# A change to a kernel

A Trainium2 kernel in Tile. Each change is traced through the code before it is run; then its result is given, and at the end why.

## The inputs

From the reference program:

~~~python
D_MODEL = 1024
BATCH = 1
SEQ = 512
DEPTH = 1
HEAD_DIM = 64
MIX_WIDTH = D_MODEL
NSA_WIDTH = MIX_WIDTH // 2
DSA_WIDTH = MIX_WIDTH - NSA_WIDTH
NSA_HEADS = NSA_WIDTH // HEAD_DIM
NSA_KV_HEADS = 2
NSA_KV_W = NSA_KV_HEADS * HEAD_DIM
DSA_HEADS = DSA_WIDTH // HEAD_DIM
DSA_KV_HEADS = 2
DSA_KV_W = DSA_KV_HEADS * HEAD_DIM
IDX_HEADS = 4
IDX_DIM = 64
CMP_BLOCK = 32
CMP_STRIDE = 16
CMP_HIDDEN = 256
SEL_BLOCK = 64
SEL_TOPN = 16
WINDOW = 512
DSA_TOPK_MAX = 256
ROPE_THETA = 10000.0
EPS = 1e-6
Q_BLOCK = 128
SEL_Q_BLOCK = 64
NEG = -1e30
FORCE = 1e6
ATTN_SCALE = HEAD_DIM ** -0.5
IN_WIDTHS = (NSA_WIDTH, NSA_KV_W, NSA_KV_W, NSA_KV_W, NSA_KV_W, NSA_KV_W, NSA_KV_W,
             3 * NSA_HEADS, NSA_WIDTH,
             DSA_WIDTH, DSA_KV_W, DSA_KV_W, IDX_HEADS * IDX_DIM, IDX_DIM, IDX_HEADS, DSA_WIDTH)
IN_COLS = sum(IN_WIDTHS)
DEPTH_2 = 2
LRU_WIDTH = D_MODEL
LRU_BLOCKS = 8
LRU_BLOCK_W = LRU_WIDTH // LRU_BLOCKS
CONV_W = 4
LRU_C = 8.0
MLA_HEADS = 8
def setup_inputs(seed=0):
    out = dict(first_inputs(seed))
    for name, value in second_inputs(seed + 1).items():
        if name != "x":
            out[name + "_2"] = value
    return out
def setup_inputs(seed=0):
    import zlib
    import numpy as np
    out = dict(_drawn_inputs(seed))
    spreads = {}
    factors = {'norm_gain': 8.0,
     'nsa_q_gain': 8.0,
     'nsa_kc_gain': 31.504,
     'nsa_ks_gain': 8.0,
     'nsa_kw_gain': 8.0,
     'cmp_pe_k': 8.0,
     'cmp_k_b1': 29.639,
     'cmp_pe_v': 12.041,
     'cmp_v_b1': 64.0,
     'dsa_q_gain': 8.0,
     'dsa_k_gain': 8.0,
     'conv_b_2': 200.0,
     'lru_ba_2': 200.0,
     'lru_bx_2': 200.0,
     'q_norm_g_2': 64.0,
     'kv_norm_g_2': 64.0,
     'final_norm_g_2': 143.72,
     'b_ada_2': 7.228,
     'conv_w_2': 7.153,
     'lru_wa_2': 64.0,
     'lru_wx_2': 22.332,
     'lru_a_param_2': 64.0,
     'w_ffn_in_2': 8.0,
     'w_ffn_out_2': 8.0}
    for name, (base, spread) in spreads.items():
        noise = np.random.default_rng([zlib.crc32(name.encode()), seed]).standard_normal(out[name].shape)
        drawn = base * np.exp(spread * noise) if base else spread * noise
        out[name] = __import__('jax').numpy.asarray(drawn.astype(out[name].dtype))
    for name, factor in factors.items():
        out[name] = (out[name] * factor).astype(out[name].dtype)
    return out
~~~

## The kernel

This version passes the check below. Parts that the changes do not touch are left out, as marked.

~~~python
from contextlib import ExitStack
import concourse.bass as bass
import concourse.tile as tile
from concourse import mybir
from concourse._compat import with_exitstack
F32 = mybir.dt.float32
F32R = mybir.dt.float32r
BF16 = mybir.dt.bfloat16
I32 = mybir.dt.int32
AF = mybir.ActivationFunctionType
ALU = mybir.AluOpType
AX = mybir.AxisListType
S = 512
NT = 4
D = 1024
KD = 8
NEG = -1e30
# ... lines 18 to 20 left out
KF = FF // 128
SEGS = [(0, 8), (8, 8), (16, 6)]
L2 = 2
VW = 67
MH = 8
FB = 10
AB = 2
# ... lines 28 to 33 left out
PI_HALF = 1.5707963267948966
# ... lines 35 to 38 left out
def hybrid_kernel(ctx: ExitStack, tc: tile.TileContext, a: dict, out: bass.AP):
    nc = tc.nc
    PSUM = bass.MemoryType.PSUM
    const = ctx.enter_context(tc.tile_pool(name="const", bufs=1))
    wpool = ctx.enter_context(tc.tile_pool(name="wpool", bufs=1))
    psp = ctx.enter_context(tc.tile_pool(name="psp", bufs=1, space=PSUM))
    NB = {"mm": 2, "s": 3, "pt": 2, "o": 1}
    class HP:
        def __init__(self, pool, counts):
            self.pool, self.counts = pool, counts
        def tile(self, shape, dt, tag, name, bufs=None):
            return self.pool.tile(shape, dt, tag=tag, name=name, bufs=bufs or self.counts[tag])
    pS = HP(ctx.enter_context(tc.tile_pool(name="pS", bufs=1)), {"sq": 2})
    def bank(tag):
        return psp.tile([128, 512], F32, tag=tag, name=tag, bufs=NB[tag])
    uid = [0]
    def name(s):
        uid[0] += 1
        return f"{s}{uid[0]}"
    def act(o, i, f=AF.Copy, **kw):
        nc.scalar.activation(o, i, f, **kw)
    def tt(o, x, y, op, e=None):
        (e or nc.vector).tensor_tensor(o, x, y, op)
    def sub_l(o, x, h):
        nc.vector.tensor_tensor(o, x, h.bitcast(F32), ALU.subtract)
    def split_s(h, l, x, s_):
        act(h, x, scale=s_)
        nc.vector.scalar_tensor_tensor(l, x, s_, h.bitcast(F32), ALU.mult, ALU.subtract)
    def split(h, l, x):
        act(h, x)
        sub_l(l, x, h)
    eng = {"wl": nc.vector}
    def wsplit(src, n, keep=False):
        raw = wpool.tile([128, 1024], F32, tag="raw", name=name("raw"), bufs=3)
        h = wpool.tile([128, 1024], F32R, tag="wh", name=name("wh"), bufs=3)
        l = wpool.tile([128, 1024], F32R, tag="wl", name=name("wl"), bufs=3)
        with tc.high_priority(offset=600):
            nc.sync.dma_start(raw[:, :n], src)
            act(h[:, :n], raw[:, :n])
            tt(l[:, :n], raw[:, :n], h[:, :n].bitcast(F32), ALU.subtract, eng["wl"])
        return (h, l, raw) if keep else (h, l)
    def urgent():
        return tc.high_priority(offset=100000)
    def wraw(src, n):
        raw = wpool.tile([128, 1024], F32, tag="raw", name=name("raw"), bufs=3)
        nc.sync.dma_start(raw[:, :n], src)
        return raw
    def drain(gen):
        for _ in gen:
            pass
# ... lines 89 to 91 left out
    def mm(o, l, r, start, stop):
        nc.tensor.matmul(o, l, r, start=start, stop=stop)
    ident = const.tile([128, 128], F32, name="ident")
    ident_b = const.tile([128, 128], BF16, name="ident_b")
# ... lines 96 to 98 left out
    small = const
    pwr = const.tile([128, 32], F32, name="pwr")
    nc.vector.memset(pwr, 0.5)
    act(pwr, pwr, scale=-1.0)
# ... lines 103 to 105 left out
    class Norm:
        def __init__(self):
            self.n = 0
        def add(self, x_kt):
            if self.n == 0:
                sq = self.acc = pX.tile([128, S], F32, name="sa")
            else:
                sq = pS.tile([128, S], F32, "sq", name("sq"))
            act(sq, x_kt, AF.Square)
            if self.n:
                tt(self.acc, self.acc, sq, ALU.add)
            self.n += 1
    def proj_T(hs, wh, wl, ps, c0=0, k0=0, k1=None, width=128, kstride=128, n=None):
        n = n or len(hs)
        first = last = True
        for k in range(k0, n if k1 is None else k1):
            h, l = hs[k]
            o = k * kstride + c0
            ah, al = wh[:, o:o + width], wl[:, o:o + width]
            mm(ps, ah, h, first and k == 0, False)
            mm(ps, ah, l, False, False)
            mm(ps, al, h, False, last and k == n - 1)
# ... lines 128 to 142 left out
    def proj_T_steps(hs, wh, wl, ps):
        for k in range(len(hs)):
            proj_T(hs, wh, wl, ps, k0=k, k1=k + 1)
            yield
# ... lines 147 to 151 left out
    mods, parts = [], [const.tile([128, 48, 2], F32, name="part")] * 2
    for l in range(L2):
        mods.append(const.tile([128, 48], F32, name=f"mod{l}"))
# ... lines 155 to 157 left out
                w = wpool.tile([128, 512], F32, tag="ada", name=name("ada"), bufs=AB)
# ... lines 159 to 165 left out
    DV, GP = nc.vector, nc.gpsimd
    procs = []
    def go(gen):
        p = [gen, 0]
        procs.append(p)
        step(p)
        return p
# ... lines 173 to 178 left out
        for _ in range(n):
# ... lines 180 to 184 left out
    def pe(ns):
        clock[0] += ns
        while clock[0] >= TICK:
            clock[0] -= TICK
            tick()
    def finish(p):
        while p in procs:
            step(p)
    plan = []
    loaded, ready, count = {}, {}, [0, 0, 0]
    def load_chunk():
        i = count[0]
        if i < len(plan):
            key, l, o, n, _ = plan[i]
            raw = wpool.tile([128, 1024], F32, tag="raw", name=name("raw"), bufs=3)
            nc.sync.dma_start(raw[:, :n], (a[key] if l is None else a[key][l])[:, o:o + n])
            loaded[i] = raw
            count[0] += 1
    def split_chunk(i):
        n, e = plan[i][3:]
        raw = loaded.pop(i)
# ... lines 206 to 208 left out
        h = wpool.tile([128, 1024], F32R, tag="wh", name=name("wh"), bufs=3)
        lo = wpool.tile([128, 1024], F32R, tag="wl", name=name("wl"), bufs=3)
# ... lines 211 to 213 left out
        if ahead[0] == 1 and e is GP:
            for c in (0, 512):
                p_ = slice(c, min(c + 512, n))
# ... lines 217 to 220 left out
    splitting = []
    ahead = [2]
    def run_ahead(i):
        yield 1
        while count[1] <= min(i + ahead[0], len(plan) - 1):
            k = count[1]
            count[1] += 1
            yield from split_chunk(k)
        if count[0] <= i + 3:
            load_chunk()
    def take(key, l, o, n):
# ... lines 232 to 238 left out
        while count[1] <= i:
            count[1] += 1
            finish(go(split_chunk(count[1] - 1)))
        splitting.append(go(run_ahead(i)))
        count[2] += 1
        return ready.pop(i)
    def later(n, gen):
        yield n
        yield from gen
    def w_dense(hs, w, ps, k0=0, k1=None, n=KD, need=None):
        for k in range(k0, n if k1 is None else k1):
            if need:
                need(k)
            proj_T(hs, w[0], w[1], ps, k0=k, k1=k + 1, n=n)
            tick()
    b1 = ctx.enter_context(ExitStack())
    pB = b1.enter_context(tc.tile_pool(name="pB", bufs=1, reuse_waits="tile"))
# ... lines 256 to 262 stand in the diff
    KAh = pB.tile([128, 6, S], F32R, name="KAh")
    KAl = pB.tile([128, 6, S], F32R, name="KAl")
    VA = pB.tile([128, NT, 3, 2, 2, 64], F32R, name="VA")
    rbx = pB.tile([128, S], F32, name="rbx")
    ngain = const.tile([128, 8], F32, name="ngain")
    rsx = pP.tile([128, NT], F32, name="rsx")
    CG = pP.tile([128, 5, NT, 64], F32, name="CG")
    SG = pP.tile([128, 5, NT, 64], F32, name="SG")
    def load_x():
        xs = []
        for hf in range(2):
            z_ = B.tile([128, 4, S], F32, "Z", name("x0"))
            for k in range(4):
                kt = hf * 4 + k
                nc.sync.dma_start(z_[:, k, :], a["xT"][:, kt * S:(kt + 1) * S])
                xs.append(z_[:, k, :])
                yield xs
    W1 = a["w1"]
    off = {}
    o_ = 0
    for nm_, w_ in (("E", 348), ("C", 384), ("A", 512), ("Dv", 384), ("kv", 256), ("Bq", 512), ("z", 1024)):
        off[nm_] = o_
        o_ += w_ * 8
    WD = {"E": 348, "C": 384, "A": 512, "Dv": 384, "Bq": 512}
    def plan1(o, n, e=None):
        plan.append(("w1", None, o, n, e or DV))
    def plan_n(key, cw=None, es=(DV, GP, DV, GP)):
        C = WD[key]
        for c in range(4):
            plan1(off[key] + c * 2 * C, 2 * C, es[c])
            if cw is not None:
                plan.append(("cw1", cw, c * 1024, 1024, None))
    plan_n("E")
    plan1(off["kv"], 1024, GP)
    plan_n("C", 0)
    plan1(off["kv"] + 1024, 1024, GP)
    plan_n("A", 1, (GP, GP, GP, GP))
    plan_n("Bq", None, (GP, GP, GP, GP))
# ... lines 301 to 306 stand in the diff
    load_chunk()
    next(xs0)
    next(xs0)
    load_chunk()
    next(xs0)
    next(xs0)
    load_chunk()
    for _ in xs0:
        pass
    nc.sync.dma_start(ident, a["cst"][:, 0:128])
# ... lines 317 to 328 left out
    cmpmask = cst[:, 0:128].rearrange("p (t c) -> p t c", t=NT)
    valid = cst[:, 128:132]
# ... lines 331 to 337 left out
    hs = []
    sax = P.tile([128, S], F32, "cp", name("sax"))
    def x_parts(k):
        h = H.tile([128, S], F32R, "H", name("hh"))
        l_ = H.tile([128, S], F32R, "H", name("hl"))
# ... lines 343 to 345 left out
    def x_square(k):
# ... lines 347 to 349 left out
        sq = P.tile([128, S], F32, "cp", name("sq"))
# ... lines 351 to 376 left out
    gates = pB.tile([128, NT, 24], F32, name="gates")
    wis = pB.tile([128, NT, 4], F32, name="wis")
    def dense_N(key, before=None, beside=None):
        C = WD[key]
# ... lines 381 to 387 left out
        for c in range(4):
# ... lines 389 to 391 left out
            for t in range(NT):
                ts = slice(t * 128, (t + 1) * 128)
# ... lines 394 to 414 left out
        ps = bank("pt")
        ts = slice(t * 128, (t + 1) * 128)
# ... lines 417 to 419 left out
        def fin():
            yield
            src = ps[:, :n * 128].rearrange("p (k q) -> p k q", k=n)
            halves = [(slice(e * 64, e * 64 + 64), slice(64 - e * 64, 128 - e * 64), dst[:, e:2 * n:2, ts])
                      for e in range(2)]
            for m, o_, d in halves:
                act(d[m], src[m])
            for m, o_, d in halves:
                sub_l(d[o_], src[m], d[m])
        go(fin())
    def to_k(dh, dl, R, t, n):
        ps = bank("pt")
        ts = slice(t * 128, (t + 1) * 128)
# ... lines 433 to 435 left out
        def fin():
            yield
            src = ps[:, :n * 128].rearrange("p (k q) -> p k q", k=n)
            act(dh[:, :, ts], src)
            sub_l(dl[:, :, ts], src, dh[:, :, ts])
        go(fin())
    QIK = H.tile([128, 8, S], F32R, "Q", name("QIK"))
    QN = H.tile([128, 8, S], F32R, "Q", name("QN"))
    KIh, KIl = QIK[:, 4, :], QIK[:, 5, :]
    QI = [QIK[:, h, :] for h in range(4)]
# ... lines 446 to 484 left out
                    r_ = pS.tile([128, 512], F32, "sq", name("rel"))
# ... lines 486 to 491 left out
    masks = {}
# ... lines 493 to 508 left out
    KK = [(KAh[:, h, :], KAl[:, h, :]) for h in range(6)]
# ... lines 510 to 565 left out
    VV = [VA[:, :, h // 2, h % 2] for h in range(6)]
# ... lines 567 to 573 left out
    KCh = pB.tile([128, 2, 32], F32R, name="KCh")
    KCl = pB.tile([128, 2, 32], F32R, name="KCl")
    VC = pB.tile([32, 2, 2, 64], F32R, name="VC")
# ... lines 577 to 582 left out
        ps = bank("s")
# ... lines 584 to 598 left out
        box = []
# ... lines 600 to 613 left out
    def cmp_end(s, ps):
# ... lines 615 to 624 left out
        if s == 0:
            k3 = kc[:31, 0:128].rearrange("p (g d) -> p g d", g=2)
            sq = kc[:31, 128:256].rearrange("p (g d) -> p g d", g=2)
# ... lines 628 to 641 left out
            tp = bank("pt")
# ... lines 643 to 653 left out
    ahead[0] = 1
# ... lines 655 to 678 left out
    ahead[0] = 2
    go(settled(cE, post_E))
    k0 = kv_tile(0)
    cC = dense_N("C", beside=cmp_step(0, k0))
    go(settled(cC, post_C))
    k1 = kv_tile(1)
    cA = dense_N("A", beside=cmp_step(1, k1))
    go(settled(cA, lambda c_: post_q(c_, 0, 0, QN)))
    cB = dense_N("Bq")
    QD = H.tile([128, 8, S], F32R, "Q", name("QD"))
    go(settled(cB, lambda c_: post_q(c_, 4, 1, QD)))
    go(settled(dense_N("Dv"), post_V))
    zt = [B.tile([128, 4, S], F32, "Z", name("z")) for _ in range(2)]
    def z_out(n, r, ps):
        yield
        z_ = zt[n][:, r, :]
        tt(z_, ps, rbx, ALU.mult)
        yield
        act(z_, z_, AF.Silu)
    for r in range(4):
        w = take("w1", None, off["z"] + r * 1024, 1024)
        ps = bank("mm")
        w_dense(hs, w, ps)
        go(z_out(0, r, ps))
# ... lines 703 to 890 stand in the diff
    isres = pp.tile([128, S], F32, name="isres")
# ... lines 892 to 897 stand in the diff
        u = rp.tile([128, 40], F32, name=name("spt"))
        ap_ = v
# ... lines 900 to 909 stand in the diff
        nc.vector.tensor_scalar(e, ap_, -1.0, 0.0, ALU.mult, ALU.max)
# ... lines 911 to 919 stand in the diff
        posr = rp.tile([128, S], I32, name="posr")
        nc.sync.dma_start(posr, bass.AP(tensor=a["posr"].tensor, offset=a["posr"].offset, ap=[[0, 128], [1, S]]))
        invf = rp.tile([128, 32], F32, name="invf")
        nc.sync.dma_start(invf, a["invf"])
# ... lines 924 to 932 stand in the diff
        kk = rp.tile([128, NT, 32], F32, name="kk")
        tt(ang, posf[:, :, None].to_broadcast([128, NT, 32]), invf[:, None, :].to_broadcast([128, NT, 32]), ALU.mult)
        nc.vector.tensor_scalar(kk, ang, INV_2PI, MAGIC, ALU.mult, ALU.add)
        nc.vector.tensor_scalar(kk, kk, MAGIC, None, ALU.subtract)
# ... lines 937 to 1033 stand in the diff
        new()
        yield
        sq = pS.tile([128, S], F32, "sq", name("sq"))
        if m == 0:
            st["acc"] = sq = Lp.tile([128, S], F32, "F", name("sa"))
        act(sq, x[m], AF.Square)
        if gain is not None:
            h, l_ = (Lp.tile([128, S], F32R, "R", name("xg")) for _ in range(2))
            act(h, x[m], scale=gain[:, m:m + 1])
            st["xg"].append((h, l_))
        yield
        if m:
            tt(st["acc"], st["acc"], sq, ALU.add)
        if gain is not None:
            nc.vector.scalar_tensor_tensor(l_, x[m], gain[:, m:m + 1], h.bitcast(F32), ALU.mult, ALU.subtract)
    def rms(acc):
# ... lines 1050 to 1061 left out
    def enter(st, gain, shift, weights):
        hs, first, box = [], [], {"n": 0}
# ... lines 1064 to 1102 left out
        xg = st["xg"]
# ... lines 1104 to 1117 left out
        ahead[0] = 2
# ... lines 1119 to 1135 left out
        hs, first, need = enter(st, sc1, mod, [w_in(0), w_in(1)])
        gw = {}
        def small_w(key, hf):
            raw = wpool.tile([128, 512], F32, tag="ada", name=name("gw"), bufs=AB)
# ... lines 1140 to 1160 left out
            sq = pS.tile([128, S], F32, "sq", name("sq"))
# ... lines 1162 to 1218 left out
            def fin():
                yield
                res = []
                for ps, b0 in pair_:
                    r_ = Lp.tile([128, S], F32, "F", name("ri"))
                    act(r_, ps, AF.Sigmoid, bias=vec[:, b0 + m:b0 + m + 1])
                    res.append(r_)
                ris[m] = res
                yield
                tt(res[1], res[1], xc, ALU.mult, nc.gpsimd)
# ... lines 1229 to 1231 left out
            def fin(ps):
                ga = gas[m] = Lp.tile([128, S], F32, "F", name("ga"))
                yield
                act(ga, ps, AF.Sigmoid)
            w_tile(8 + m, fin)
        def gate_b(m, beside=None):
            def fin(ps):
                g_ = gb[m] = Lp.tile([128, S], F32, "G", name("gb"))
                raw_gb.append(g_)
                yield
                act(g_, ps)
# ... lines 1243 to 1253 left out
                sq = sqs[m] = pS.tile([128, S], F32, "sq", name("a2"))
# ... lines 1255 to 1296 left out
            def fin():
                yield
                if g is None:
                    act(h, ps)
                    yield 2
                    sub_l(l_, ps, h)
                else:
                    act(h, ps, AF.Identity, scale=g)
                    yield 2
                    nc.vector.scalar_tensor_tensor(l_, ps, g, h.bitcast(F32), ALU.mult, ALU.subtract)
# ... lines 1307 to 1314 left out
        st = {"xg": [], "last": []}
        for p_ in range(4):
# ... lines 1317 to 1345 left out
        for _ in att:
            pass
        hs, first, need = enter(st, sc1[:, 8:16], mod[:, 24:32], [("ffi", l, k * 1024, 1024) for k in range(2)])
        if l == 0:
            pa = go(later(24, ada_steps(1, 0, 48, 4)))
        st = {"xg": [], "last": []}
        nxt = None
        for c0, n in SEGS:
# ... lines 1354 to 1401 left out
        pend = []
        def use():
            w, j, hf = pend.pop(0)
            nc.vector.scalar_tensor_tensor(w, w, 1.0, c_bc[:, hf * 512:(hf + 1) * 512], ALU.mult, ALU.mult,
                                           accum_out=parts[l][:, j, hf:hf + 1])
# ... lines 1407 to 1409 left out
                    w = wpool.tile([128, 512], F32, tag="ada", name=name("ada"), bufs=AB)
# ... lines 1411 to 1420 left out
        for hf in range(2):
# ... lines 1422 to 1425 left out
        wh, wl, _ = take("uqr", l, 0, 1024)
# ... lines 1427 to 1432 left out
            tmp = pS.tile([128, S], F32, "sq", name("rt"))
# ... lines 1434 to 1452 left out
    def mla(l, cq, ckv, kph, kpl, qr, gb, ys, sig_b, st, sc1, scale_f):
        hw, VS, QR, QK, PT, PS, due = {}, {}, {}, {}, {}, {}, {}
# ... lines 1455 to 1464 left out
            def fin():
                yield
                vh = Lp.tile([128, S], F32R, "R", name("vh"))
                vl = Lp.tile([128, S], F32R, "R", name("vl"))
                act(vh, ps)
                yield
                sub_l(vl, ps, vh)
                VS[hp].append((vh, vl))
# ... lines 1473 to 1527 left out
                sm = small.tile([128, 4], F32, tag="st", name=name("st"), bufs=12)
# ... lines 1529 to 1538 left out
        def turn2(hd, t):
# ... lines 1540 to 1550 left out
            def fin():
                src = tp[:, :(t + 1) * 128].rearrange("p (k q) -> p k q", q=128)
                act(h[:, :t + 1, ts], src)
                yield
                sub_l(l_[:, :t + 1, ts], src, h[:, :t + 1, ts])
            pe(107 * (t + 1))
            go(fin())
        def pv_head(hd):
# ... lines 1559 to 1569 left out
            def fin():
                last = hd == MH - 1
# ... lines 1572 to 1589 left out
        ahead[0] = 1
        yy = {}
        def wo2(m):
# ... lines 1593 to 1595 left out
        for i in range(n):
            hd, k = divmod(i, 4)
            last = hd + 1 == MH
# ... lines 1599 to 1621 left out
        w_dense(yy, w0, p0, 4, 5)
        turn2(*seq[n - 1])
        w_dense(yy, w0, p0, 5, 6)
        w1 = wo2(1)
        p1 = bank("mm")
        w_dense(yy, w1, p1, 0, 2)
        pv_head(MH - 1)
        w_dense(yy, w1, p1, 2, 7)
        w_dense(yy, w0, p0, 6)
        for m in range(KD):
            if m == 1:
                w_dense(yy, w1, p1, 7)
            elif m:
                p0 = bank("mm")
                w_dense(yy, wo2(m), p0)
# ... lines 1637 to 1643 stand in the diff
        finish(p)
    for rb in rms(st["acc"]):
        pass
    for kt in range(KD):
        o_ = Lp.tile([128, S], F32, "F", name("fo"))
        nc.vector.scalar_tensor_tensor(o_, x[kt], fgain[:, kt:kt + 1], rb, ALU.mult, ALU.mult)
        nc.sync.dma_start(out[kt * 128:(kt + 1) * 128, :], o_)
def _pack(w, cols, kt0=0, kt1=None):
    K = w.shape[0] // 128
    w = w.reshape(K, 128, w.shape[1])[kt0:kt1]
    w = w[:, :, cols]
    return w.transpose(1, 0, 2).reshape(128, -1)
def _layout(inp):
# ... lines 1657 to 1662 left out
    ident = np.eye(128, dtype=f)
    mask = np.where(ar(128)[None, :] <= ar(128)[:, None], f(0), f(NEG)).astype(f)
    inv1 = np.power(10000.0, -(ar(32, dtype=np.float64) / 32)).astype(f)
    def tab(pos):
        ang = (pos.astype(f)[:, None] * inv1[None, :]).astype(f).astype(np.float64)
# ... lines 1668 to 1688 left out
    E = np.concatenate([ar(2584, 2840), ar(2840, 2904), ar(2904, 2908), ar(1280, 1304)])
    C = np.concatenate([ar(768, 896), ar(1024, 1152), ar(2328, 2456)])
    Dv = np.concatenate([ar(896, 1024), ar(1152, 1280), ar(2456, 2584)])
    perm = [np.concatenate([ar(64) + (gg * 4 + r) * 64 for gg in range(2)]) for r in range(4)]
    parts = [_pack(w, E), _pack(w, C), _pack(w, ar(512)), _pack(w, Dv),
# ... lines 1694 to 1717 left out
    w2, vec, lwa, lwx, uqr, uqk, wo2, ffi, ffo = ([] for _ in range(9))
    for l in range(L2):
        w = g["w_in_2"][l]
        p_ = [_pack(w, ar(1024, 1472))]
# ... lines 1722 to 1724 left out
        vec.append(np.concatenate([_vec(cw[j]) for j in range(4)] + [
            _vec(g["conv_b_2"][l]), g["lru_ba_2"][l].T, g["lru_bx_2"][l].T, _vec(g["lru_a_param_2"][l]),
            _vec(g["q_norm_g_2"][l]), _vec(g["kv_norm_g_2"][l])], 1))
# ... lines 1728 to 1766 left out
~~~

## The check

Each version is built for the chip and then run in the instruction-level simulator with its race detector on. The run must end, and the outputs must be finite and agree with the reference within bounds. A version can fail by a data race, a semaphore race, a deadlock, NaN or inf, wrong values, a read of memory that it has not written, or a refusal by the build. The simulator fills memory that was never written with NaN and refuses most reads of bytes that still belong to an earlier tile. Tile gives a tile its slot at its first write; tiles of one tag take their slots in the order in which the code first writes them, while other ready work may be reordered; a deadlock over slots is found when the kernel is built.

## Change 1, to the kernel above

~~~diff
--- before.py
+++ after.py
@@ -256,7 +256,7 @@
     pH = b1.enter_context(tc.tile_pool(name="pH", bufs=1, reuse_waits="tile"))
     prep_ctx = ExitStack()
     pP = prep_ctx.enter_context(tc.tile_pool(name="pP", bufs=1, reuse_waits="tile", side="right"))
-    prep_ctx.enter_context(tc.manual_schedule())
+    ctx.enter_context(tc.manual_schedule())
     B = HP(pB, {"Z": 2})
     H = HP(pH, {"H": 16, "Q": 2})
     P = HP(pP, {"R": 3, "cp": 4})
@@ -301,6 +301,39 @@
     plan_n("Dv", None, (GP, GP, GP, GP))
     for r in range(4):
         plan1(off["z"] + r * 1024, 1024, (GP, GP, GP, GP)[r])
+    for r in range(4):
+        plan1(off["z"] + (4 + r) * 1024, 1024, GP)
+    for m in range(KD):
+        plan.append(("wo1", None, m * 1024, 1024, GP if m < 3 else DV))
+    GB = ((0, 1), (2, 3), (4,), (6, 7))
+    EP, EG = 3, 5
+    def chunks(key, l, o, n, count=1, e=None):
+        plan.extend((key, l, o + k * n, n, e or DV) for k in range(count))
+    for l in range(L2):
+        def w2_(k, e=None):
+            chunks("w2", l, 3584 + k * 1024, 1024, 1, e)
+        w2_(0), w2_(1)
+        for k in range(4):
+            chunks("w2", l, k * 896, 896, 1, DV if k % 2 else GP)
+        for p_ in range(4):
+            if p_:
+                w2_(2 * p_, GP), w2_(2 * p_ + 1, GP)
+            if p_ == 2:
+                chunks("uqr", l, 0, 1024, 1)
+            if p_ == EP:
+                w2_(16 + EG)
+            for k in range(2):
+                w2_(8 + 2 * p_ + k, DV if p_ == 2 else GP)
+            for m in GB[p_]:
+                if m == KD - 1:
+                    chunks("uqk", l, 0, 1024)
+                w2_(16 + m)
+        chunks("uqk", l, 1024, 1024, 3, GP)
+        chunks("wo2", l, 0, 1024, 3, GP)
+        chunks("wo2", l, 3072, 1024, 5)
+        for c0, n in SEGS:
+            chunks("ffi", l, 2 * c0 * 1024, 1024, 2 * n)
+            chunks("ffo", l, c0 * 1024, n * 128, KD)
     xs0 = load_x()
     x0 = next(xs0)
     nc.sync.dma_start(ngain, a["ngain"])
@@ -703,188 +736,225 @@
     while procs:
         tick()
     prep_ctx.close()
-    def z_proj(n):
-        for r in range(4):
-            wh, wl = wsplit(W1[:, off["z"] + (n * 4 + r) * 1024:off["z"] + (n * 4 + r + 1) * 1024], 1024)
-            ps = bank("mm")
-            yield from proj_T_steps(hs, wh, wl, ps)
-            tt(zt[n][:, r, :], ps, rbx, ALU.mult)
-            act(zt[n][:, r, :], zt[n][:, r, :], AF.Silu)
     pC = ctx.enter_context(tc.tile_pool(name="pC", bufs=1, reuse_waits="tile", side="right"))
     c_bc = pC.tile([128, D], F32, name="c_bc")
     nc.sync.dma_start(c_bc, bass.AP(tensor=a["c"].tensor, offset=a["c"].offset, ap=[[0, 128], [1, D]]))
     for l in range(L2):
         nc.sync.dma_start(mods[l], a["bada"][l])
     att_ctx = ExitStack()
-    A = HP(att_ctx.enter_context(tc.tile_pool(name="pA", bufs=1, side="right", reuse_waits="tile")), {"p": 10, "pth": 3, "ptl": 3, "pc": 1})
-    def head_softmax(q, kh, kl, t, coef, mask):
+    A = HP(att_ctx.enter_context(tc.tile_pool(name="pA", bufs=1, side="right", reuse_waits="tile")),
+           {"p": 10, "pth": 3, "ptl": 3, "pc": 1, "st": 5})
+    TS = (3, 0, 2, 1)
+    units = [(br, t, g) for t in TS for g in range(2) for br in range(2)] + [(2, t, g) for t in TS for g in range(2)]
+    probs, stats, due, pcs = {}, {}, {}, {}
+    def score(u, r):
+        br, t, g = u
+        hd = g * 4 + r
+        kh, kl = KK[br * 2 + g]
+        q = (QD if br == 2 else QN)[:, hd, t * 128:(t + 1) * 128]
         W = 128 * (t + 1)
         N = max(W, 256)
         ps = bank("s")
-        mm(ps[:, :N], q[:, t * 128:(t + 1) * 128], kh[:, :N], True, False)
-        mm(ps[:, :N], q[:, t * 128:(t + 1) * 128], kl[:, :N], False, False)
-        if mask is None:
+        mm(ps[:, :N], q, kh[:, :N], True, False)
+        mm(ps[:, :N], q, kl[:, :N], False, False)
+        if br == 2 and t:
+            mm(ps[:, :W], ident_b, masks[t], False, True)
+        else:
             mm(ps[:, t * 128:W], ident_b, mask_b, False, True)
-        else:
-            mm(ps[:, :W], ident_b, mask, False, True)
-        st = small.tile([128, 4], F32, tag="st", name=name("st"), bufs=12)
-        nc.vector.tensor_reduce(st[:, 1:2], ps[:, :W], AX.X, ALU.max, negate=True)
-        p = A.tile([128, 512], F32, "p", name("p"))
-        act(p[:, :W], ps[:, :W], AF.Exp, bias=st[:, 1:2], accum_out=st[:, 2:3])
-        nc.vector.reciprocal(st[:, 3:4], st[:, 2:3])
-        if coef is None:
-            nc.gpsimd.tensor_scalar(p[:, :W], p[:, :W], st[:, 3:4], 0.0, ALU.mult, ALU.add)
-        else:
-            nc.gpsimd.tensor_scalar(p[:, :W], p[:, :W], st[:, 3:4], coef, ALU.mult, ALU.mult)
-        return p
-    def split_pt(tp, n=128):
-        ph = A.tile([128, S], F32R, "pth", name("pth"))
-        pl = A.tile([128, S], F32R, "ptl", name("ptl"))
-        act(ph[:n], tp[:n])
-        sub_l(pl[:n], tp[:n], ph[:n])
-        return ph, pl
-    def turn(ps_list, kb):
+        if r == 0:
+            probs[u], due[u] = [], []
+            stats[u] = A.tile([128, 12], F32, "st", name("st"))
+        st = stats[u]
+        def fin():
+            yield
+            nc.vector.tensor_reduce(st[:, r:r + 1], ps[:, :W], AX.X, ALU.max, negate=True)
+            yield
+            p = A.tile([128, 512], F32, "p", name("p"))
+            act(p[:, :W], ps[:, :W], AF.Exp, bias=st[:, r:r + 1], accum_out=st[:, 4 + r:5 + r])
+            probs[u].append(p)
+            if r < 3:
+                return
+            yield
+            nc.vector.reciprocal(st[:, 8:12], st[:, 4:8])
+            for k in range(4):
+                p = probs[u][k][:, :W]
+                if br == 2:
+                    nc.gpsimd.tensor_scalar(p, p, st[:, 8 + k:9 + k], 0.0, ALU.mult, ALU.add)
+                else:
+                    c = (g * 4 + k) * 3 + br + 1
+                    nc.gpsimd.tensor_scalar(p, p, st[:, 8 + k:9 + k], gates[:, t, c:c + 1], ALU.mult, ALU.mult)
+        due[u].append(go(fin()))
+        pe(2 * N / 2.4 + (W if br == 2 else 128) / 2.4)
+    def cmp_probs(t):
+        ps = bank("s")
+        for h in range(8):
+            q_ = QN[:, h, t * 128:(t + 1) * 128]
+            mm(ps[:, h * 32:(h + 1) * 32], q_, KCh[:, h // 4, :], True, False)
+            mm(ps[:, h * 32:(h + 1) * 32], q_, KCl[:, h // 4, :], False, True)
+        stt = small.tile([128, 24], F32, tag="stc", name=name("stc"), bufs=2)
+        def fin():
+            yield 2
+            pc = pcs[t] = A.tile([128, 256], F32, "pc", name("pc"))
+            p3 = pc.rearrange("p (h c) -> p h c", h=8)
+            tt(p3, ps[:, :256].rearrange("p (h c) -> p h c", h=8), cmpmask[:, t, None, :].to_broadcast([128, 8, 32]), ALU.add)
+            nc.vector.tensor_reduce(stt[:, 0:8], p3, AX.X, ALU.max)
+            yield
+            tt(p3, p3, stt[:, 0:8, None].to_broadcast([128, 8, 32]), ALU.subtract, nc.gpsimd)
+            yield 2
+            act(pc, pc, AF.Exp)
+            yield
+            nc.vector.tensor_reduce(stt[:, 8:16], p3, AX.X, ALU.add)
+            nc.vector.reciprocal(stt[:, 16:24], stt[:, 8:16])
+            nc.vector.scalar_tensor_tensor(stt[:, 16:24], gates[:, t, 0::3], valid[:, t:t + 1], stt[:, 16:24], ALU.mult, ALU.mult)
+            yield
+            tt(p3, p3, stt[:, 16:24, None].to_broadcast([128, 8, 32]), ALU.mult, nc.gpsimd)
+        due["c", t] = [go(fin())]
+        pe(16 * 53)
+    def turned(srcs, n=128):
         tp = bank("pt")
         for r in range(4):
-            nc.tensor.transpose(tp[:, r * 128:(r + 1) * 128], ps_list[r][:, kb * 128:(kb + 1) * 128], ident)
-        return split_pt(tp)
-    def cmp_turn(t, g):
-        tp = bank("pt")
-        for r in range(4):
-            nc.tensor.transpose(tp[:32, r * 128:(r + 1) * 128], pcs[t][:, (g * 4 + r) * 32:(g * 4 + r + 1) * 32], ident)
-        return split_pt(tp, 32)
-    def pv(o, V, ph, pl, start, stop):
+            nc.tensor.transpose(tp[:n, r * 128:(r + 1) * 128], srcs[r], ident)
+        box = []
+        def fin():
+            yield
+            ph = A.tile([128, S], F32R, "pth", name("pth"))
+            act(ph[:n], tp[:n])
+            yield
+            pl = A.tile([128, S], F32R, "ptl", name("ptl"))
+            sub_l(pl[:n], tp[:n], ph[:n])
+            box.extend((ph[:n], pl[:n]))
+        p = go(fin())
+        pe(4 * 107)
+        return p, box
+    outs = {}
+    parts1 = []
+    def pv(p, box, V, key, start, end):
+        finish(p)
+        if start:
+            outs[key] = bank(("o", "o")[len(parts1) % 2])
+            parts1.append(key)
+        o = outs[key]
         v = V.rearrange("p a d -> p (a d)")
-        n = v.shape[0]
-        mm(o, v, ph[:n], start, False)
-        mm(o, v, pl[:n], False, stop)
-    mix = []
+        mm(o, v, box[0], start, False)
+        mm(o, v, box[1], False, end)
+        if end:
+            ends[key] = go(out_tile(o, *key))
+        pe(427)
+    ends = {}
+    MX = []
     def out_tile(o, g, t, br):
         z = zt[br]
         m, s_ = (slice(0, 64), slice(64, 128)) if g == 0 else (slice(64, 128), slice(0, 64))
+        last = br and t == TS[-1] and g
+        yield
         c = pS.tile([128, S], F32, "sq", name("oc"))
         act(c[m], o[s_])
+        yield
         tt(c[m], o[m], c[m], ALU.add)
         zz = z[m, :, t * 128:(t + 1) * 128]
-        tt(zz, zz, c[m].rearrange("p (r q) -> p r q", r=4), ALU.mult, None if br and t == TS[-1] else nc.gpsimd)
+        tt(zz, zz, c[m].rearrange("p (r q) -> p r q", r=4), ALU.mult, None if last else nc.gpsimd)
         if br and g:
-            mix_part(t)
-    pcs = {}
-    def cmp_probs(t):
-        ps = bank("s")
-        for h in range(8):
-            g = h // 4
-            q_ = QN[:, h, t * 128:(t + 1) * 128]
-            mm(ps[:, h * 32:(h + 1) * 32], q_, KCh[:, g, :], True, False)
-            mm(ps[:, h * 32:(h + 1) * 32], q_, KCl[:, g, :], False, True)
-        pc = A.tile([128, 256], F32, "pc", name("pc"))
-        p3 = pc.rearrange("p (h c) -> p h c", h=8)
-        stt = small.tile([128, 24], F32, tag="stc", name=name("stc"), bufs=2)
-        tt(p3, ps[:, :256].rearrange("p (h c) -> p h c", h=8), cmpmask[:, t, None, :].to_broadcast([128, 8, 32]), ALU.add)
-        nc.vector.tensor_reduce(stt[:, 0:8], p3, AX.X, ALU.max)
-        tt(p3, p3, stt[:, 0:8, None].to_broadcast([128, 8, 32]), ALU.subtract)
-        act(pc, pc, AF.Exp)
-        nc.vector.tensor_reduce(stt[:, 8:16], p3, AX.X, ALU.add)
-        nc.vector.reciprocal(stt[:, 16:24], stt[:, 8:16])
-        nc.vector.scalar_tensor_tensor(stt[:, 16:24], gates[:, t, 0::3], valid[:, t:t + 1], stt[:, 16:24], ALU.mult, ALU.mult)
-        tt(p3, p3, stt[:, 16:24, None].to_broadcast([128, 8, 32]), ALU.mult)
-        pcs[t] = pc
-    TS = (3, 0, 2, 1)
-    units = [(br, t, g) for t in TS for g in range(2) for br in range(2)] + [(2, t, g) for t in TS for g in range(2)]
-    probs = {}
-    LEAD, LAG = 2, 2
-    def s_step(u, r):
+            if not MX:
+                MX.append(H.tile([128, 8, S], F32R, "Q", name("MX")))
+            yield 1 if last else 3
+            ts = slice(t * 128, (t + 1) * 128)
+            act(MX[0][:, 0:4, ts], z[:, :, ts])
+            yield
+            tt(MX[0][:, 4:8, ts], z[:, :, ts], MX[0][:, 0:4, ts].bitcast(F32), ALU.subtract, None if last else nc.gpsimd)
+    def z_steps():
+        for r in range(4):
+            w = take("w1", None, off["z"] + (4 + r) * 1024, 1024)
+            ps = bank("mm")
+            for k in range(KD):
+                proj_T(hs, *w[:2], ps, k0=k, k1=k + 1)
+                if k == KD - 1:
+                    go(z_scaled(r, ps))
+                pe(640)
+                yield
+    def z_scaled(r, ps):
+        yield
+        tt(zt[1][:, r, :], ps, rbx, ALU.mult)
+        if r == 3:
+            yield
+            for k in range(4):
+                act(zt[1][:, k, :], zt[1][:, k, :], AF.Silu)
+    mix, early = [], []
+    def mix_first():
+        for r in range(4):
+            h = H.tile([128, S], F32R, "H", name("mh"))
+            l = H.tile([128, S], F32R, "H", name("ml"))
+            act(h, zt[0][:, r, :])
+            yield
+            tt(l, zt[0][:, r, :], h.bitcast(F32), ALU.subtract, nc.gpsimd)
+            mix.append((h, l))
+    def early_steps(b_):
+        w = take("wo1", None, len(early) * 1024, 1024)
+        ps = bank(b_)
+        early.append((w, ps))
+        for k in range(4):
+            proj_T(mix, *w[:2], ps, k0=k, k1=k + 1, n=8)
+            pe(640)
+            yield
+    def after_first():
+        for t in TS:
+            for g in range(2):
+                finish(ends[g, t, 0])
+        pm = go(mix_first())
+        for _ in range(5):
+            yield
+        finish(pm)
+        yield from early_steps("mm")
+    queue = [(u, r) for u in units for r in range(4)]
+    def run_scores(n):
+        for _ in range(min(n, len(queue))):
+            score(*queue.pop(0))
+    zs, more = z_steps(), after_first()
+    late = []
+    cmp_probs(TS[0])
+    done = 4 + 2
+    run_scores(done)
+    n_step = 0
+    for k, u in enumerate(units):
         br, t, g = u
-        hd = g * 4 + r
-        kh, kl = KK[br * 2 + g]
-        if br < 2:
-            if br == 0 and g == 0 and r == 0:
-                cmp_probs(t)
-            p = head_softmax(QN[:, hd], kh, kl, t, gates[:, t, hd * 3 + br + 1:hd * 3 + br + 2], None)
-        else:
-            p = head_softmax(QD[:, hd], kh, kl, t, None, masks[t][:, :128 * (t + 1)] if t else None)
-        probs.setdefault(u, []).append(p)
-    def attention():
-        late, scores_ = [], [(u, r) for u in units for r in range(4)]
-        def run_scores(n):
-            while scores_ and n > 0:
-                s_step(*scores_.pop(0))
-                n -= 1
-        def finish():
-            (ph, pl), V, o_, st_, en_, fin = late.pop(0)
-            pv(o_, V, ph, pl, st_, en_)
-            if fin:
-                out_tile(*fin)
-        done = 4 + LEAD
-        run_scores(done)
-        o = None
-        for k, (br, t, g) in enumerate(units):
-            if br != 1:
-                o = bank("o")
-            steps = [None] if br == 0 else []
-            steps += list(range(t + 1))
-            for j, kb in enumerate(steps):
-                goal = 4 * (k + 1) + LEAD + (4 * (j + 1) + len(steps) - 1) // len(steps)
-                run_scores(goal - done)
-                done = max(done, goal)
-                if kb is None:
-                    late.append((cmp_turn(t, g), VC[:, g], o, True, False, None))
-                else:
-                    end = br != 0 and kb == t
-                    late.append((turn(probs[br, t, g], kb), VV[br * 2 + g][:, kb], o, br == 2 and kb == 0, end,
-                                 (o, g, t, br // 2) if end else None))
-                yield
-                if len(late) > LAG:
-                    finish()
-        while late:
-            finish()
-    def mix_split(z, r):
-        h = H.tile([128, S], F32R, "H", name("mh"))
-        l = H.tile([128, S], F32R, "H", name("ml"))
-        split(h, l, z[:, r, :])
-        return h, l
-    MX = []
-    def mix_part(t):
-        if not MX:
-            MX.append(H.tile([128, 8, S], F32R, "Q", name("MX")))
-        ts = slice(t * 128, (t + 1) * 128)
-        act(MX[0][:, 0:4, ts], zt[1][:, :, ts])
-        sub_l(MX[0][:, 4:8, ts], zt[1][:, :, ts], MX[0][:, 0:4, ts])
-    early = []
-    def out_weights(m):
-        return wsplit(a["wo1"][:, m * 1024:(m + 1) * 1024], 1024)
-    def after_first():
-        for r in range(4):
-            mix.append(mix_split(zt[0], r))
-            yield
-        for m in range(2):
-            w = out_weights(m)
-            ps = bank("mm")
-            for k in range(4):
-                proj_T(mix, *w, ps, k0=k, k1=k + 1, n=8)
-                yield
-            early.append((w, ps))
-    zs = z_proj(1)
-    more = after_first()
-    fill4 = ada(0, 0, 16)
-    for k, _ in enumerate(attention()):
-        if k >= 34:
-            next(fill4, None)
-        if k < 50:
-            if k % 3 != 2:
-                next(zs, None)
-        else:
-            next(more, None)
+        if (br, g) == (1, 1) and k + 1 < 16:
+            cmp_probs(units[k + 1][1])
+        steps = ([None] if br == 0 else []) + list(range(t + 1))
+        for j, kb in enumerate(steps):
+            goal = 4 * (k + 1) + 2 + (4 * (j + 1) + len(steps) - 1) // len(steps)
+            run_scores(goal - done)
+            done = max(done, goal)
+            key = g, t, br // 2
+            if kb is None:
+                for p in due.pop(("c", t), ()):
+                    finish(p)
+                late.append((*turned([pcs[t][:, (g * 4 + r) * 32:(g * 4 + r + 1) * 32] for r in range(4)], 32),
+                             VC[:, g], key, True, False))
+            else:
+                for p in due.pop(u, ()):
+                    finish(p)
+                end = br != 0 and kb == t
+                late.append((*turned([p[:, kb * 128:(kb + 1) * 128] for p in probs[u]]),
+                             VV[br * 2 + g][:, kb], key, br == 2 and kb == 0, end))
+            if n_step < 50:
+                if n_step % 3 != 2:
+                    next(zs, None)
+            else:
+                next(more, None)
+            n_step += 1
+            if len(late) > 2:
+                pv(*late.pop(0))
+        probs[u] = None
+    drain(zs)
+    while late:
+        pv(*late.pop(0))
     drain(more)
-    drain(fill4)
-    mix += [(MX[0][:, r], MX[0][:, 4 + r]) for r in range(4)]
     att_ctx.close()
     pp = ctx.enter_context(tc.tile_pool(name="pp", bufs=1, reuse_waits="tile", side="right"))
     pX = ctx.enter_context(tc.tile_pool(name="pX", bufs=1, reuse_waits="tile", side="right"))
     x = []
-    for xr in load_x():
-        pass
-    nrm = Norm()
+    xs0 = load_x()
+    for _ in range(4):
+        xr = next(xs0)
     CC2 = pp.tile([128, NT, 64], F32, name="CC2")
     SS2 = pp.tile([128, NT, 64], F32, name="SS2")
     nres = pp.tile([128, S], F32, name="nres")
@@ -892,6 +962,8 @@
     fgain = pp.tile([128, KD], F32, name="fgain")
     vecs = [pp.tile([128, VW], F32, name=f"vec{l}") for l in range(L2)]
     sps = []
+    rp_ctx = ExitStack()
+    rp = rp_ctx.enter_context(tc.tile_pool(name="rp", bufs=1, reuse_waits="tile", side="right"))
     def softplus8(v, rp):
         sp = pp.tile([128, 8], F32, tag="sp8", name=name("sp8"), bufs=2)
         sm = pp.tile([128, 8], F32, tag="sm8", name=name("sm8"), bufs=2)
@@ -900,10 +972,13 @@
         ab, e, w, d, ln = (u[:, k * 8:(k + 1) * 8] for k in range(5))
         act(ab, ap_, AF.Abs)
         act(e, ab, AF.Exp, scale=-1.0)
+        yield 2
         nc.vector.tensor_scalar(w, e, 1.0, None, ALU.add)
         nc.vector.tensor_scalar(d, w, -1.0, None, ALU.add)
         tt(d, e, d, ALU.subtract)
+        yield
         act(ln, w, AF.Ln)
+        yield 3
         nc.vector.reciprocal(w, w)
         tt(d, d, w, ALU.mult)
         tt(d, d, ln, ALU.add)
@@ -911,9 +986,7 @@
         tt(d, d, e, ALU.add)
         nc.vector.tensor_scalar(sp, d, 8.0, None, ALU.mult)
         nc.vector.tensor_scalar(sm, d, -8.0, None, ALU.mult)
-        return sp, sm
-    rp_ctx = ExitStack()
-    rp = rp_ctx.enter_context(tc.tile_pool(name="rp", bufs=1, reuse_waits="tile", side="right"))
+        sps.append((sp, sm))
     def tables():
         posi = rp.tile([128, NT], I32, name="posi")
         nc.sync.dma_start(posi, a["pos"])
@@ -924,9 +997,10 @@
         for l in range(L2):
             nc.sync.dma_start(vecs[l], a["vec"][l])
         nc.sync.dma_start(fgain, a["fgain"])
-        yield
+        yield 8
         nc.vector.tensor_scalar(isres, posr, 0.0, None, ALU.is_equal)
         nc.vector.tensor_scalar(nres, isres, -1.0, 1.0, ALU.mult, ALU.add)
+        yield 4
         posf = rp.tile([128, NT], F32, name="posf")
         nc.vector.tensor_copy(posf, posi)
         ang = rp.tile([128, NT, 32], F32, name="ang")
@@ -937,97 +1011,104 @@
         for piece in PI2:
             nc.vector.scalar_tensor_tensor(ang, kk, -piece, ang, ALU.mult, ALU.add)
         nc.vector.tensor_scalar(ang, ang, PI_LO, -PI_LO, ALU.min, ALU.max)
-        yield
+        yield 3
         act(SS2[:, :, 32:64], ang, AF.Sin)
+        act(kk, ang, AF.Abs)
+        yield 2
+        nc.vector.tensor_scalar(kk, kk, -1.0, PI_HALF, ALU.mult, ALU.add)
+        yield
+        act(CC2[:, :, 0:32], kk, AF.Sin)
         act(SS2[:, :, 0:32], SS2[:, :, 32:64], scale=-1.0)
-        act(kk, ang, AF.Abs)
-        nc.vector.tensor_scalar(kk, kk, -1.0, PI_HALF, ALU.mult, ALU.add)
-        act(CC2[:, :, 0:32], kk, AF.Sin)
         act(CC2[:, :, 32:64], CC2[:, :, 0:32])
-        yield
+        yield 4
         for l in range(L2):
-            sps.append(softplus8(vecs[l][:, 56:64], rp))
-            yield
-    def out_proj(acts, load, update, first, nacc=3, ksplit=4):
-        for m in range(len(first), nacc):
-            w = load(m)
-            ps = bank(("mm", "mm", "s")[m])
-            proj_T(acts, *w, ps, k1=ksplit)
-            first.append((w, ps))
-        for m in range(KD):
-            if m < nacc:
-                w, ps = first[m]
-                proj_T(acts, *w, ps, k0=ksplit)
-            else:
-                w = load(m)
-                ps = bank("mm")
-                proj_T(acts, *w, ps)
-            update(m, ps)
+            yield from softplus8(vecs[l][:, 56:64], rp)
+            yield 3
     def scales(mod):
         sc1 = small.tile([128, 16], F32, tag="sc1", name=name("sc1"), bufs=2)
         nc.vector.tensor_scalar(sc1[:, 0:8], mod[:, 8:16], 1.0, None, ALU.add)
         return sc1
-    def raw_part(m, gain, pool, tag):
-        h, l = (pool.tile([128, S], F32R, tag, name("xg")) for _ in range(2))
-        act(h, x[m], scale=gain[:, m:m + 1])
-        nc.vector.scalar_tensor_tensor(l, x[m], gain[:, m:m + 1], h.bitcast(F32), ALU.mult, ALU.subtract)
-        return h, l
-    xg = []
+    def ada_first():
+        pend = []
+        def use():
+            w, j, hf = pend.pop(0)
+            nc.vector.scalar_tensor_tensor(w, w, 1.0, c_bc[:, hf * 512:(hf + 1) * 512], ALU.mult, ALU.mult,
+                                           accum_out=parts[0][:, j, hf:hf + 1])
+        for j0 in (8, 0):
+            for j in range(j0, j0 + 8):
+                for hf in range(2):
+                    w = (rp if hf else wpool).tile([128, 512], F32, tag="ada", name=name("ada"), bufs=AB)
+                    nc.sync.dma_start(w, a["ada"][0, :, j * D + hf * 512:j * D + (hf + 1) * 512])
+                    pend.append((w, j, hf))
+                    if len(pend) >= 4:
+                        use()
+                    yield 2
+            while pend:
+                use()
+            for hf in range(2):
+                tt(mods[0][:, j0:j0 + 8], mods[0][:, j0:j0 + 8], parts[0][:, j0:j0 + 8, hf], ALU.add)
+            if j0:
+                box1.append(scales(mods[0]))
+    box1, xg = [], []
     XQ = H.tile([128, 8, S], F32R, "Q", name("XQ"))
-    def update1(m, ps):
+    sa = pX.tile([128, S], F32, name="sa")
+    def settle1(m, ps):
+        yield
         x_ = pX.tile([128, S], F32, tag=f"x{m}", name=f"x{m}")
         tt(x_, ps, xr[m], ALU.add)
         x.append(x_)
-        nrm.add(x_)
-        if m < 4:
-            xg.append(raw_part(m, sc1, H, "H"))
+        yield
+        if m == 0:
+            act(sa, x_, AF.Square)
+            return
+        sq = pS.tile([128, S], F32, "sq", name("sq"))
+        act(sq, x_, AF.Square)
+        yield
+        tt(sa, sa, sq, ALU.add)
+    def xg_parts():
+        while not box1:
+            yield
+        for m in range(KD):
+            while len(x) <= m:
+                yield
+            sc1 = box1[0]
+            if m < 4:
+                h, l = (H.tile([128, S], F32R, "H", name("xg")) for _ in range(2))
+            else:
+                h, l = XQ[:, 2 * (m - 4)], XQ[:, 2 * (m - 4) + 1]
+            act(h, x[m], scale=sc1[:, m:m + 1])
+            yield
+            nc.vector.scalar_tensor_tensor(l, x[m], sc1[:, m:m + 1], h.bitcast(F32), ALU.mult, ALU.subtract)
+            xg.append((h, l))
+    mix += [(MX[0][:, r], MX[0][:, 4 + r]) for r in range(4)]
+    jobs = [go(tables()), go(ada_first())]
+    xp = go(xg_parts())
+    ahead[0] = 1
+    drain(early_steps("mm"))
+    ahead[0] = 0
+    drain(early_steps("s"))
+    for p in ends.values():
+        finish(p)
+    drain(xs0)
+    for m in range(KD):
+        if m < 3:
+            w, ps = early[m]
+            w_dense(mix, w, ps, 4)
+            if m < 2:
+                ahead[0] = m + 1
+                splitting.append(go(run_ahead(count[2] - 1)))
         else:
-            h, l = XQ[:, 2 * (m - 4)], XQ[:, 2 * (m - 4) + 1]
-            act(h, x_, scale=sc1[:, m:m + 1])
-            nc.vector.scalar_tensor_tensor(l, x_, sc1[:, m:m + 1], h.bitcast(F32), ALU.mult, ALU.subtract)
-            xg.append((h, l))
-        if m < 6:
-            next(tabs, None)
-    sc1 = scales(mods[0])
-    tabs = tables()
-    out_proj(mix, out_weights, update1, early)
-    drain(tabs)
+            w = take("wo1", None, m * 1024, 1024)
+            ps = bank("mm")
+            w_dense(mix, w, ps)
+        sp_ = go(settle1(m, ps))
+    for p in (*jobs, sp_, xp):
+        finish(p)
+    sc1 = box1[0]
     rp_ctx.close()
     b1.close()
     MS = 192.0 ** -0.5
     Lp = HP(ctx.enter_context(tc.tile_pool(name="block2", bufs=1, reuse_waits="tile")), {"R": 20, "PT": 4, "G": 16, "F": FB, "qr": 1})
-    ctx.enter_context(tc.manual_schedule())
-    GB = ((0, 1), (2, 3), (4,), (6, 7))
-    EP, EG = 3, 5
-    def chunks(key, l, o, n, count=1, e=None):
-        plan.extend((key, l, o + k * n, n, e or DV) for k in range(count))
-    for l in range(L2):
-        def w2_(k, e=None):
-            chunks("w2", l, 3584 + k * 1024, 1024, 1, e)
-        w2_(0), w2_(1)
-        for k in range(4):
-            chunks("w2", l, k * 896, 896, 1, DV if k % 2 else GP)
-        for p_ in range(4):
-            if p_:
-                w2_(2 * p_, GP), w2_(2 * p_ + 1, GP)
-            if p_ == 2:
-                chunks("uqr", l, 0, 1024, 1)
-            if p_ == EP:
-                w2_(16 + EG)
-            for k in range(2):
-                w2_(8 + 2 * p_ + k, DV if p_ == 2 else GP)
-            for m in GB[p_]:
-                if m == KD - 1:
-                    chunks("uqk", l, 0, 1024)
-                w2_(16 + m)
-        chunks("uqk", l, 1024, 1024, 3, GP)
-        chunks("wo2", l, 0, 1024, 3, GP)
-        chunks("wo2", l, 3072, 1024, 5)
-        for c0, n in SEGS:
-            chunks("ffi", l, 2 * c0 * 1024, 1024, 2 * n)
-            chunks("ffo", l, c0 * 1024, n * 128, KD)
-    for k in range(3):
-        load_chunk()
     clock[0] = 0.0
     POOL_L = (2, 4, 6)
     def settle_x(m, st, gain, new):
@@ -1637,7 +1718,7 @@
             def new(m=m, ps=p1 if m == 1 else p0):
                 nc.vector.scalar_tensor_tensor(x[m], ps, mods[l][:, 16 + m:17 + m], x[m], ALU.mult, ALU.add)
             st["last"].append(go(settle_x(m, st, sc1[:, 8:16], new)))
-    st = {"xg": xg, "last": [], "acc": nrm.acc}
+    st = {"xg": xg, "last": [], "acc": sa}
     for l in range(L2):
         st, sc1 = layer(l, st, sc1)
     for p in st["last"]:
~~~

### Trace

1. The diff, hunk by hunk.
   - `tc.manual_schedule()` moves from `prep_ctx` to `ctx`, so it covers the rest of the kernel.
   - `plan` gains z 4–7, wo1 0–7 and all block-2 chunks early (tags `raw`, `wh`, `wl`, 3 each).
   - Attention is rewritten as generators: banks `s` 3, `pt` 2, `o` 1; pA tags `p` 10, `pth` 3, `ptl` 3, `pc` 1, new `st` 5; `sq` 2; `Q` 2; `H` 16.
   - x reload is split into 4 calls plus a drain (tag `Z`, 2).
   - `rp` opens earlier; `softplus8` and `tables` get longer yields.
   - New `ada_first` (tag `ada` in both `wpool` and `rp`), `settle1` and `xg_parts` replace `out_proj` and `Norm`.
   - The block-2 plan and its three `load_chunk()` calls go; `acc` becomes `sa`.

2. Space. pA adds 5 × 64 = 320 bytes (48 padded to 64): 20480 + 6144 + 6144 + 1024 + 320 = 34112, with `c_bc` 38208 on the right. Afterwards the right holds `c_bc` 4096, pp about 6840, pX 9 × 2048 = 18432, and rp about 3550 + 4096 for its two `ada` tiles, near 37010. That is below the attention peak. The left side is unchanged. Only the 320 bytes raise the attention peak; the unseen parts of `const` prevent a complete total.

3. Counting attention steps. For each t and g, br 0 and 1 give (t+2)+(t+1) steps; over t and g that is 48. Br 2 gives 20, so 68. `next(zs)` runs for `n_step < 50` unless `n_step % 3 == 2`: 34 calls. `z_steps` yields 4 × 8 = 32 times, so its last matmul precedes step 50.

4. Does `after_first` meet a missing `ends[g, t, 0]`? The first `next(more)` is at n_step 50. Step 47, the last br-1 end (t=1, g=1), is popped when `late` holds 47, 48, 49, at n_step 49. All eight keys exist by then.

5. Could br-2 `out_tile` multiply zt[1] before its Silu? The first br-2 end is step 51, popped at 53. `z_scaled(3)` starts around step 46 and needs two ticks; each step adds at least 855 to the clock. TICK is in a left-out line. The order holds for any TICK up to a few thousand.

6. `p` slots. At the last step of unit k, `goal = 4*(k+1)+2+4`, so unit k has 4 probabilities live, unit k+1 has 4, and 2 more: 10 of 10. The next score is emitted only after the last transposes of unit k. `finish(p)` over `due.pop(u)` ends all four `fin`s before `probs[u]` is indexed, and r=3 comes last, so `probs[u][k]` exists for its scaling loop. `st` has at most three units live, under 5.

7. `pc` has one slot. `cmp_probs` for the next t is called at unit (1, t, 1), after (0, t, 1) emitted its `turned` on `pcs[t]`. The write in `fin` therefore follows every read. `due.pop(("c", t))` finishes it before `pcs[t]` is read.

8. `pth`/`ptl`: `late` reaches 3 and `pv` pops before the next `turned`, so three are live. `finish(p)` fills `box` before `box[0]` is used.

9. Bank `o` has one slot: could a new `o` be written while the old one still has an unemitted reader? At the tail, step 65's end is popped, then `while late` starts step 66's group after only `pe(427)`. `out_tile` needs two ticks for `act(c[m], o[s_])` and `tt(c[m], o[m], ...)`. If TICK exceeds that, the PE write is coded before those reads. Even then, PE waits for ScalarE and VectorE work that depends only on the earlier matmul. These engines have their own instruction streams, as the Trainium skill's architecture page states, so this wait alone makes no cycle. A cycle would need a reader queued behind an instruction that itself needs the later PE work; none is printed between. Whether the builder nevertheless demands global order is not shown; the risk stays open but small.

10. `sq` has two slots. `c` lives from the act to the zz product, one tick apart. The tightest ends are steps 55, 56, 57; each is separated by transposes and `pv`, about 855 plus scores. Three would have to write within one tick to jam, so ordinary tick sizes clear this. `settle1`'s `sq` starts after `for p in ends.values(): finish(p)`.

11. `Q`: QIK, QN, QD, MX, XQ. MX is first written in `out_tile` with br and g, after all QN scores (units 0–15) were emitted, taking QN's slot. XQ takes QD's, first written in `xg_parts` m=4, after all scores. `H`: 8 mix tiles take hs slots from step 50 on, after z_steps ended; 8 xg tiles take the other 8. Sum 16.

12. `Z`: the first four `next(xs0)` replace zt[0], last read by `mix_first`, finished in `after_first`. The second tile replaces zt[1] in `drain(xs0)`, after all `ends` finish. `settle1` reads `xr[4..7]` later; the list is shared, so they are present.

13. Weight slots during wo1. Taking e0 splits e1 and e2 at most (3 of 3 `wh`). With `ahead` 1 and then 0, takes of e1 and e2 split nothing beyond e2, while raws e3, e4, e5 load: 3 of 3. After m=0, `run_ahead(count[2]-1)` with ahead 1 splits e3 into e0's slot, whose matmuls are emitted; after m=1, e4 replaces e1. `take` at m=3 follows m=2's `w_dense`. Loads go on to w2 through `count[0] <= i + 3`, replacing the removed three calls. The take order z, wo1, w2 matches `plan`.

14. PSUM accumulation: `early` opens two `mm` banks and one `s`, each its own bank. Start is at `k == 0` and stop at `k == n - 1`, with n=8 for both halves. Bank `mm` for m=3 follows `settle1(0)` by many `tick()` calls.

15. `ada_first`: `pend` reaches 4 with 2 tiles in each pool, and `use()` precedes the fifth DMA. The factors j 8–15 come first, then `scales` reads mod 8–16; shifts 0–7 are added before `finish(jobs)` returns. `xg_parts` loops on `box1` and `len(x)`; jobs and `sp_` are finished before `xp`, so it ends. `rp_ctx.close()` follows the last rp access.

16. Engine rules: the new GpSimd operands (`p3`, `stt`, `zz`, `mh`/`ml`, MX) are all SBUF; PSUM reads are on VectorE or ScalarE. Each VectorE op has one PSUM input: `tt(c[m], o[m], c[m])`, `sub_l(pl, tp, ph)`. All legal.

17. Weighing. Every tag count closes at or under its limit. The riskiest access is the one-slot `o` bank in `while late`; the two-reader chain of `out_tile`, which needs only the earlier matmul, closes it unless the builder insists on global order. A slot deadlock is the likeliest failure if one exists; a pass is expected.

Verdict before the run: it passes the check (chance of passing: 73 in 100).

### Result

The version passed the check.

## Why change 1 passed

A near version deadlocked:

~~~text
DeadlockException: Deadlock detected!
Tile raw342_2686 (needed by I-2687, InstDMACopy from kernel.py::200) is waiting for a slot of tag 'raw' of pool 'wpool' (bufs=3); all of that tag's slots are held by raw218_1837, raw242_2024, raw284_2282.
Tile p236_1995 (needed by I-1996, InstActivation from kernel.py::59) is waiting for a slot of tag 'p' of pool 'pA' (bufs=10); all of that tag's slots are held by p224_1912, p225_1914, p226_1922, p228_1937, p229_1951, p230_1953, p231_1960, p233_1972, p234_1985, p235_1987.
[cut]
~~~

From that version to this one:

~~~diff
--- before.py
+++ after.py
@@ -912,5 +912,5 @@
     late = []
     cmp_probs(TS[0])
-    done = 4 + 6
+    done = 4 + 2
     run_scores(done)
     n_step = 0
@@ -921,5 +921,5 @@
         steps = ([None] if br == 0 else []) + list(range(t + 1))
         for j, kb in enumerate(steps):
-            goal = 4 * (k + 1) + 6 + (4 * (j + 1) + len(steps) - 1) // len(steps)
+            goal = 4 * (k + 1) + 2 + (4 * (j + 1) + len(steps) - 1) // len(steps)
             run_scores(goal - done)
             done = max(done, goal)
@@ -953,6 +953,7 @@
     pX = ctx.enter_context(tc.tile_pool(name="pX", bufs=1, reuse_waits="tile", side="right"))
     x = []
-    for xr in load_x():
-        pass
+    xs0 = load_x()
+    for _ in range(4):
+        xr = next(xs0)
     CC2 = pp.tile([128, NT, 64], F32, name="CC2")
     SS2 = pp.tile([128, NT, 64], F32, name="SS2")
@@ -1083,12 +1084,18 @@
     jobs = [go(tables()), go(ada_first())]
     xp = go(xg_parts())
+    ahead[0] = 1
     drain(early_steps("mm"))
+    ahead[0] = 0
     drain(early_steps("s"))
     for p in ends.values():
         finish(p)
+    drain(xs0)
     for m in range(KD):
         if m < 3:
             w, ps = early[m]
             w_dense(mix, w, ps, 4)
+            if m < 2:
+                ahead[0] = m + 1
+                splitting.append(go(run_ahead(count[2] - 1)))
         else:
             w = take("wo1", None, m * 1024, 1024)
~~~

The tightest place is tag `p`, with ten slots. At the last step of unit k, `goal = 4 * (k + 1) + 2 + ...` reaches 4k + 10 scores. The 4k tiles of earlier units have had their transposes written, so ten are live: unit k's four, the next unit's four and two more. An eleventh comes only after unit k's last `turned`.

The near version used 6 instead of 2: `done` starts at 10, and unit 0's first step, with five steps, already asks for 4 + 6 + 1 = 11. That Exp needs a slot which frees only after unit 0's later transposes. With two `pt` banks, those need `act(ph[:n], tp[:n])`, which is written later on ScalarE, whose order `tc.manual_schedule()` fixes. The circle closes. The message fits: `p236_1995` waits while ten listed `p` tiles hold every slot. The rule comes from the code's counts and the message.

The `raw` line is likely a consequence, with the splits that would free those tiles stuck behind the same stall, but the message is cut. The deferred half of `load_x` and the `ahead` settings also differ; whether either alone would deadlock was not run. The deadlock arose while building, so no program existed.

On a chip. No chip run of this version is shown, and a pass in the simulator leaves that open.

The trace in hindsight. The forecast was right. Step 6 decided it: ten live probabilities against ten slots, the count that the near version overran.

Step 17 ranked the `o` bank as riskiest, whereas the near run jammed on `p`, which step 6 had already closed.

Steps 5, 9 and 10 rest on the value of TICK, in a left-out line, and step 2 on an incomplete space total; the pass settles those doubts for this version as far as the build and simulator go. Step 9's worry about "global order" is settled likewise. Steps 12 and 13 recount correctly, but the cut message does not show which fault their lines prevent.

To carry over. When a loop issues work ahead of its consumers under a fixed schedule, count the live tiles of each tag at the loop's last step and its first, and compare with `bufs`; then check whether the slot's release, or any work that it waits for, sits behind the waiting write on an in-order queue.
